# A change to a kernel

A Trainium2 kernel in raw Bass. Each change is traced through the code before it is run; then its result is given, and at the end why.

## The inputs

From the reference program:

~~~python
D_MODEL = 2048
BATCH = 1
SEQ = 128
DEPTH = 1
DEC_BATCH = 1
DEC_SEQ = 128
PAST_LEN = 128
GRID_W = 64
NORM_EPS = 1e-6
M_HEADS = 4
M_QK = 128
M_V = 256
M_CHUNK = 64
M_QK_W = M_HEADS * M_QK
M_V_W = M_HEADS * M_V
M_GATES = 4 * M_HEADS
A_HEADS = 16
A_KV = 4
A_GROUP = A_HEADS // A_KV
A_HD = 64
A_Q_W = A_HEADS * A_HD
A_KV_W = A_KV * A_HD
WINDOW = 128
ROPE_THETA = 10000.0
D_FF = 5632
N_MOD = 9
IN_SIZES = (M_QK_W, M_QK_W, M_V_W, M_V_W, M_GATES, A_Q_W, A_KV_W, A_KV_W, D_MODEL, D_MODEL)
IN_COLS = 2 * M_QK_W + 2 * M_V_W + M_GATES + A_Q_W + 2 * A_KV_W + 2 * D_MODEL
kernel_name = 'hybrid_mlstm_swa_flow_step'
~~~

The reference program's inputs, by name, type and shape:

~~~text
x_prompt: float32 [1, 128, 2048]
x_sample: float32 [1, 128, 2048]
cache_attn_k: float32 [1, 1, 128, 4, 64]
cache_attn_v: float32 [1, 1, 128, 4, 64]
state_mlstm_C: float32 [1, 1, 2, 4, 256, 128]
state_mlstm_n: float32 [1, 1, 2, 4, 128]
state_mlstm_m: float32 [1, 1, 2, 4]
c: float32 [1, 2048]
c_ctx: float32 [2048]
ada_w: float32 [1, 2048, 18432]
ada_b: float32 [1, 18432]
norm_ffn1_w: float32 [1, 2048]
ffn1_wi: float32 [1, 2048, 11264]
ffn1_wo: float32 [1, 5632, 2048]
norm_mix_w: float32 [1, 2048]
w_in: float32 [1, 2048, 8720]
mlstm_gate_b: float32 [1, 16]
mlstm_norm_w: float32 [1, 1024]
attn_q_norm_w: float32 [1, 64]
attn_k_norm_w: float32 [1, 64]
attn_sink: float32 [1, 16]
w_proj_m: float32 [1, 1024, 2048]
w_proj_a: float32 [1, 1024, 2048]
w_out: float32 [1, 2048, 2048]
norm_ffn2_w: float32 [1, 2048]
ffn2_wi: float32 [1, 2048, 11264]
ffn2_wo: float32 [1, 5632, 2048]
~~~

## The kernel

This version passes the check below. Parts that the changes do not touch are left out, as marked.

~~~python
from contextlib import ExitStack
import numpy as np
import concourse.bass as bass
from concourse import mybir
F32 = mybir.dt.float32
F32R = mybir.dt.float32r
ALU = mybir.AluOpType
ACT = mybir.ActivationFunctionType
AX = mybir.AxisListType
P = 128
D = 2048
KD = D // P
GROUPS = 2
CTX, LAT = 0, 1
TOK = GROUPS * P
CH = 512
NCH = D // CH
D_FF = 5632
FCH = D_FF // CH
MH, MQK, MV = 4, 128, 256
AH, AKV, HD = 16, 4, 64
NMOD = 9
EPS = 1e-6
# ... lines 24 to 37 stand in the diff
U_MERGE = U_IN + 8 * ZCH
U_OUT = U_MERGE + 24 * NCH
U_F2 = U_OUT + 8 * NCH
U_END = U_F2 + FFN_UNITS
AHEAD = 3
# ... lines 43 to 50 stand in the diff
    c[:, C_ID:C_ID + P] = s == t
    c[:, C_TRI:C_TRI + P] = s <= t
    c[:, C_TRI + P:C_TRI + 2 * P] = s >= t
    c[:, C_MASK:C_MASK + P] = np.where(s > t, 1e30, 0)
    c[:, C_MASK + P:C_MASK + 2 * P] = np.where(s < t, 1e30, 0)
    nf = HD // 4
    inv = np.float32(10000.0) ** (-np.arange(nf, dtype=np.float32) / np.float32(nf))
    for half, pos in enumerate((np.arange(P) // GRID_W, np.arange(P) % GRID_W)):
        ang = pos.astype(np.float32)[:, None] * inv
        o = half * 2 * nf
        c[:, C_COS + o:C_COS + o + nf] = c[:, C_COS + o + nf:C_COS + o + 2 * nf] = np.cos(ang)
        c[:, C_SIN + o:C_SIN + o + nf] = -np.sin(ang)
        c[:, C_SIN + o + nf:C_SIN + o + 2 * nf] = np.sin(ang)
    for j in range(4):
# ... lines 65 to 71 stand in the diff
        self.eng, self.sem, self.n = eng, sem, 0
    def __call__(self, *instructions):
        for ins in instructions:
            self.n += 1
            ins.then_inc(self.sem, 1)
        self.eng.wait_ge(self.sem, self.n)
def build(nc, I, O):
    ctx = ExitStack()
    with ctx:
        def sem(name):
            return ctx.enter_context(nc.semaphore(name))
# ... lines 83 to 95 left out
        xT_hi = place("xT_hi", [P, KD, TOK], F32R)
        xT_lo = place("xT_lo", [P, KD, TOK], F32R)
        raw_w = place("raw_w", [P, RAW, 4, CH])
        w_hi = place("w_hi", [P, SPL, 2, CH], F32R)
        w_lo = place("w_lo", [P, SPL, 2, CH], F32R)
        cst = place("cst", [P, C_W])
        adacols = place("adacols", [P, NMOD * KD, GROUPS])
# ... lines 103 to 111 left out
        SLOT = top[0]
        acc = place("acc", [P, GROUPS, D])
# ... lines 114 to 119 left out
        Z = place("Z", [P, GROUPS, ZW], at=SLOT)
        SCR = top[0]
        ada_w_sb = place("ada_w_sb", [P, 4, 4, CH])
        AFTER_ADA = top[0]
        gate_bc = place("gate_bc", [P, GROUPS, D], at=SCR + 16384)
# ... lines 125 to 169 left out
        sT = place("sT", [P, 2, MH, P])
        v_wk = place("v_wk", [P, 2, MH, MV], at=SCR + 16480 + 16448)
# ... lines 172 to 185 left out
        ps = nc.alloc_psum_tensor("ps", [P, 8, CH], F32)
# ... lines 187 to 194 left out
        ada_sel_done, ada_cols_done = sem("ada_sel_done"), sem("ada_cols_done")
# ... lines 196 to 198 left out
        gate_rows_ps, gate_rows_ready, gate_stored, gate_landed = (
            sem("gate_rows_ps"), sem("gate_rows_ready"), sem("gate_stored"), sem("gate_landed"))
        norm_ps, xm_ready, xT_hi_ready, xT_lo_ready = sem("norm_ps"), sem("xm_ready"), sem("xT_hi_ready"), sem("xT_lo_ready")
        silu_done, h_done, hT_ps, hT_hi_ready, hT_lo_ready, acc_done = (
            sem("silu_done"), sem("h_done"), sem("hT_ps"), sem("hT_hi_ready"), sem("hT_lo_ready"), sem("acc_done"))
        x_updated = sem("x_updated")
# ... lines 205 to 208 left out
        z_copied, misc_landed = sem("z_copied"), sem("misc_landed")
# ... lines 210 to 217 left out
        qk_ps, mb_ps, decays_ready, sT_ready, sv_ps, sv_copied, inter_ps, inter_added = (
            sem("qk_ps"), sem("mb_ps"), sem("decays_ready"), sem("sT_ready"), sem("sv_ps"), sem("sv_copied"),
            sem("inter_ps"), sem("inter_added"))
# ... lines 221 to 228 stand in the diff
        atT_ps, qT_copied, kT_copied = sem("atT_ps"), sem("qT_copied"), sem("kT_copied")
        score_ps, neg_max_ready, prob_ready, probT_ps, probT_ready, pv_done, sink_exp, ha_ready = (
            sem("score_ps"), sem("neg_max_ready"), sem("prob_ready"), sem("probT_ps"), sem("probT_ready"),
# ... lines 232 to 242 left out
        def _(sp):
            sp.dma_start(cst[:], I["consts"]).then_inc(cst_landed, 16)
            for n, name in enumerate(("c_ctx", "c", "norm_ffn1_w", "norm_mix_w", "norm_ffn2_w")):
                src = I[name].rearrange("(k p) -> k p", p=P) if len(I[name].shape) == 1 else \
                    I[name].rearrange("a (k p) -> (a k) p", p=P)
                sp.dma_start(colrows[16 * n:16 * n + 16, :], src).then_inc(rows_landed, 16)
            sp.wait_ge(ada_used, 8)
            sp.dma_start(x[:, CTX, :], I["x_prompt"][0]).then_inc(x_landed, 16)
            sp.dma_start(x[:, LAT, :], I["x_sample"][0]).then_inc(x_landed, 16)
            sp.wait_ge(ada_used, 4 * ADA_PRE - 4)
            def tile(ts, tx, src):
                at_least(sp, lo_ready, 2 * (ts + tx) - 2 * RAW + 2)
                sp.dma_start(raw_w[:, ts % RAW, :, :], src).then_inc(raw_landed[ts % RAW], 16)
            def rows(w, q):
                return w[0].rearrange("(q k p) n -> q p k n", k=4, p=P)[q]
            def ffn(f, t0):
# ... lines 259 to 263 left out
                def ffn_out(j, ts, tx):
                    src = wo[0].rearrange("(q k p) n -> p q k n", k=4, p=P)
# ... lines 266 to 295 left out
            for n in range(NCH):
                sp.wait_ge(x_updated, 2 * NCH + n + 1)
                for g, name in enumerate(("y_prompt", "y_sample")):
                    sp.dma_start(O[name][0][:, n * CH:(n + 1) * CH], x[:, g, n * CH:(n + 1) * CH]).then_inc(out_landed, 16)
# ... lines 300 to 303 left out
        def _(pool):
            pool.memset(acc[:], 0.0).then_inc(acc_done, 1)
            pool.wait_ge(ada_used, 4 * ADA_PRE + 4)
            def all_rows(ap, n):
                return ap.broadcast_to([P, n])
            pool.dma_start(wg_raw[:], I["w_in"][0].rearrange("(k p) n -> p k n", p=P)[:, :, IN_GATES:IN_GATES + NG]).then_inc(wg_landed, 16)
            for dst, src in (
                    (gateb[:], all_rows(I["mlstm_gate_b"], NG)),
                    (cache_k[:], I["cache_attn_k"][0, 0].rearrange("s k d -> s (k d)")),
                    (cache_v[:], I["cache_attn_v"][0, 0].rearrange("s k d -> s (k d)")),
                    (m_normw[:], all_rows(I["mlstm_norm_w"], MH * MV)),
# ... lines 315 to 320 left out
                pool.dma_start(dst, src).then_inc(misc_landed, 16)
# ... lines 322 to 325 left out
            def gate_load(r):
                for g in range(GROUPS):
                    row = gate_dram[r].rearrange("(a k) g p -> g a k p", a=1)[g]
                    pool.dma_start(gate_bc[:, g, :].rearrange("q (k p) -> q k p", p=P),
# ... lines 330 to 336 stand in the diff
            gate_load(0)
            pool.wait_ge(z_copied, 6)
            for g in range(GROUPS):
# ... lines 340 to 346 stand in the diff
            pool.dma_start(c_raw[:], I["state_mlstm_C"][0, 0].rearrange("d h (a p) k -> p (d h a) k", p=P)).then_inc(c_landed, 16)
            chain = Chain(pool, pool_chain)
            HN = AH + AKV
            pool.wait_ge(qk_rinv, 1)
            for g in range(GROUPS):
                z = Z[:, g, ZAQ:ZAV].rearrange("p (h d) -> p h d", d=HD)
                chain(pool.tensor_tensor(z, z, stat[:, 2, HN * g:HN * (g + 1)].unsqueeze(2).to_broadcast([P, HN, HD]), ALU.mult))
                for n, (h0, h1) in enumerate(((0, AH), (AH, HN))):
                    ins = pool.tensor_tensor(z[:, h0:h1], z[:, h0:h1], qk_w[:, n:n + 1, :].to_broadcast([P, h1 - h0, HD]), ALU.mult)
                    chain(ins)
            pool.dma_start(O["new_attn_k"][0, 0].rearrange("s k d -> s (k d)"), Z[:, CTX, ZAK:ZAV]).then_inc(kv_stored, 16)
            pool.dma_start(O["new_attn_v"][0, 0].rearrange("s k d -> s (k d)"), Z[:, CTX, ZAV:ZW]).then_inc(kv_stored, 16)
            sin = cst[:, C_SIN:C_SIN + HD].rearrange("p (a x f) -> p a x f", a=2, x=2)
            for h0, h1 in ((0, AH), (AH, HN)):
                n = h1 - h0
                z = Z[:, LAT, ZAQ + h0 * HD:ZAQ + h1 * HD].rearrange("p (h d) -> p h d", d=HD)
                z4, t4 = (t.rearrange("p h (a x f) -> p h a x f", a=2, x=2) for t in (z, head_tmp[:, 0:n, :]))
                for half in range(2):
                    for xx in range(2):
                        chain(pool.tensor_tensor(t4[:, :, half, xx, :], z4[:, :, half, 1 - xx, :],
                                                 sin[:, half, xx, :].unsqueeze(1).to_broadcast([P, n, HD // 4]), ALU.mult))
                chain(pool.tensor_tensor(z, z, cst[:, C_COS:C_COS + HD].unsqueeze(1).to_broadcast([P, n, HD]), ALU.mult))
                ins = pool.tensor_tensor(z, z, head_tmp[:, 0:n, :], ALU.add)
                if h0 == 0:
                    chain(ins)
# ... lines 372 to 375 left out
            pool.wait_ge(state_copied, 3)
            pool.wait_ge(state_copied_act, 2)
            for d in range(2):
# ... lines 379 to 385 stand in the diff
            pool.wait_ge(mix_ready, NCH)
            pool.memset(acc[:], 0.0).then_inc(acc_done, 1)
            pool.wait_ge(units_done, U_OUT)
            pool.wait_ge(gate_stored, 48)
            gate_load(1)
            pool.wait_ge(x_updated, 2 * NCH)
            gate_load(2)
        @blk.tensor
        def _(pe):
# ... lines 395 to 403 left out
            def ada_sel(c):
                pe.wait_ge(ada_rows_done, c + 1)
                at_least(pe, ada_cols_done, c)
                for b in range(4):
                    mm = pe.matmul(ps[32 * b:32 * b + 32, 7, 0:P], cst[:, C_SEL:C_SEL + 32],
# ... lines 409 to 422 left out
            def unit(us, ux, hi, lo, kb, banks, first, last):
                pe.wait_ge(lo_ready, us + ux + 1)
                slot = us % SPL
                for kk in range(2):
                    for g in range(GROUPS):
                        a_hi = hi[:, kb + kk, g * P:(g + 1) * P]
                        a_lo = lo[:, kb + kk, g * P:(g + 1) * P]
                        out = ps[:, banks + g, :]
# ... lines 431 to 434 left out
            def x_chunk(us, ux, banks, between=None, stage=None):
                for k in range(8):
                    if stage is not None:
                        pe.wait_ge(xT_lo_ready, 8 * stage + max(k + 1, 2))
                    unit(us + k, ux, xT_hi, xT_lo, 2 * k, banks, k == 0, k == 7)
                    if between:
                        between(k)
            def gate_T(vecs):
                for n, vec in enumerate(vecs):
                    mm = pe.transpose(ps[0:2 * KD, 7, n * P:(n + 1) * P],
                                      adacols[:, vec * KD:(vec + 1) * KD, :].rearrange("p k g -> p (k g)"), ident)
                mm.then_inc(gate_rows_ps, 1)
            def ffn(f, u0, stage):
                def ffn_in(i, us, ux, ada=None):
                    def g_between(k):
                        if ada is not None:
                            if k == 0:
                                ada_acc(ada)
                            if k == 2:
# ... lines 454 to 464 stand in the diff
                    first = isinstance(i, int)
                    if not first:
                        pe.wait_ge(silu_done, FCH * f + i)
                    x_chunk(us, ux, 0, g_between, stage if first else None)
                    if not first:
                        pe.wait_ge(h_done, FCH * f + i)
                        pe.wait_ge(acc_done, 45 * f + 4 * i - 3)
                    x_chunk(us + 8, ux, 2, u_between)
                def ffn_out(j, us, ux, epilogue=False):
                    for n in range(NCH):
                        banks = 4 if n % 2 == 0 else 2
                        if n == 0:
                            pe.wait_ge(hT_lo_ready, FCH * f + j + 1)
                        elif n == 1:
                            if epilogue:
                                pe.wait_ge(acc_done, 45 * f + 4 * j + 1)
                            else:
                                pe.wait_ge(h_done, FCH * f + j + 2)
                        else:
                            pe.wait_ge(acc_done, 45 * f + 4 * j + n)
                        for k in range(2):
                            unit(us + 2 * n + k, ux, hT_hi, hT_lo, 2 * k, banks, k == 0, k == 1)
                def h_transposes(i):
                    pe.wait_ge(h_done, FCH * f + i + 1)
                    if not isinstance(i, int):
                        pe.wait_ge(acc_done, 45 * f + 4 * i)
# ... lines 491 to 495 left out
                ffn_in(0, u0, 0)
                h_transposes(0)
                with pe.Fori(1, FCH) as i:
# ... lines 499 to 507 stand in the diff
            pe.transpose(ps[:, 0, 0:80], colrows[:, :], cst[0:80, C_ID:C_ID + 80]).then_inc(cols_ps, 1)
            pe.wait_ge(cond_silu, 1)
            for c in range(ADA_PRE):
# ... lines 511 to 515 left out
            pe.wait_ge(ada_cols_done, ADA_PRE)
# ... lines 517 to 519 left out
            def z_pair(c, ux):
                for m in range(2):
                    at_least(pe, z_copied, c + m - 1)
                    def between(k):
                        if k == 3:
                            ada_acc(c + m + 4 * G2 + 8)
                        if k == 5:
                            ada_sel(c + m + 4 * G2 + 8)
                        if k == 6:
                            ada_T(c + m + 4 * G2 + 8)
# ... lines 530 to 532 left out
            for k in range(KD):
                for half, xT in enumerate((xT_hi, xT_lo)):
                    mm = pe.matmul(ps[0:2 * NG, 4, 0:TOK], wg[:, k, :, :].rearrange("p a n -> p (a n)"), xT[:, k, :],
# ... lines 536 to 544 left out
            pe.wait_ge(ada_cols_done, NMOD * 4)
            gate_T((G2, G3))
            pe.wait_ge(z_copied, 7)
# ... lines 548 to 555 left out
            pe.wait_ge(z_copied, ZCH)
# ... lines 557 to 562 left out
            pe.transpose(ps[:, 4, 0:40], scan[1][:, P // 2:P // 2 + P], cst[0:40, C_ID:C_ID + 40]).then_inc(mT_ps, 1)
# ... lines 564 to 577 left out
            for g in range(GROUPS):
                for hd in range(MH):
                    mm = pe.matmul(ps[:, g, hd * P:(hd + 1) * P], qkT[:, 2 + g, hd, :], qkT[:, g, hd, :],
# ... lines 581 to 583 left out
            pe.transpose(ps[:, 6, 0:2 * MH], n0_rows[:], cst[0:2 * MH, C_ID:C_ID + 2 * MH]).then_inc(CT_ps, 1)
            pe.wait_ge(CT_copied, 3)
            pe.wait_ge(CT_copied_act, 2)
            def m_rows(i):
                d, g = i // 2, i % 2
                at_least(pe, decays_ready, i - 1)
                for hd in range(MH):
                    out = ps[:, 2 + i % 2, hd * P:(hd + 1) * P]
                    pe.matmul(out, ident, cst[:, C_MASK + d * P:C_MASK + (d + 1) * P], start=True, stop=False)
                    mm = pe.matmul(out, mcol[:, d, g * MH + hd:g * MH + hd + 1].to_broadcast([P, P]), ident,
                                   start=False, stop=True)
                mm.then_inc(mb_ps, 1)
            def sv(i):
                d, g = i // 2, i % 2
                pe.wait_ge(sT_ready, i + 1)
# ... lines 599 to 608 stand in the diff
                if i:
                    sv(i - 1)
            for n in range(2 * MH):
                d, hd = n // MH, n % MH
                at_least(pe, inter_added, n - 1)
                pe.matmul(ps[:, 6 + n % 2, 0:MV + 1], qkT[:, LAT, hd, :], CT[:, n, :], start=True, stop=True).then_inc(inter_ps, 1)
            pe.wait_ge(v_wk_ready, 2)
            pe.wait_ge(sv_copied, 16)
            for n in range(4):
                for j in range(4):
                    d, hd, a = n // 2, 2 * (n % 2) + j // 2, j % 2
                    mm = pe.matmul(ps[:, 2 + n, j * P:(j + 1) * P], v_wk[:, d, hd, a * P:(a + 1) * P],
                                   Z[:, CTX, ZK + hd * MQK:ZK + (hd + 1) * MQK], start=True, stop=True)
                mm.then_inc(state_ps, 1)
            for hd in range(MH):
                mm = pe.matmul(ps[0:2, 0, hd * P:(hd + 1) * P], wk[:, hd, :], Z[:, CTX, ZK + hd * MQK:ZK + (hd + 1) * MQK],
# ... lines 625 to 629 left out
            for n in range(4):
                g = n // 2
                for j in range(4):
                    o = ZAQ + (4 * (n % 2) + j) * P
                    mm = pe.transpose(ps[:, n, j * P:(j + 1) * P], Z[:, g, o:o + P], ident)
# ... lines 635 to 657 left out
            def values(i):
# ... lines 659 to 661 left out
                for c in range(4 if i < 4 else 2):
                    hd = 4 * i + c if i < 4 else 2 * (i - 4) + c
                    out = ps[:, 4 + hd // 8, (hd % 8) * HD:(hd % 8 + 1) * HD]
                    v = ZAV + hd // 4 * HD
                    if i < 4:
                        mm = pe.matmul(out, probT[:, i % 2, c * P:(c + 1) * P], Z[:, CTX, v:v + HD], start=True, stop=True)
                    else:
                        o = 2 * c * P
                        pe.matmul(out, probT[:, i % 2, o:o + P], Z[:, LAT, v:v + HD], start=True, stop=False)
# ... lines 671 to 682 left out
            def blocks_T(at, done):
                for j in range(8):
                    for b in range(2):
                        for g in range(GROUPS):
                            mm = pe.transpose(ps[:, j, b * TOK + g * P:b * TOK + (g + 1) * P], at(g, 2 * j + b), ident)
# ... lines 688 to 694 stand in the diff
                at_least(pe, sgm_ready, n)
                x_chunk(U_MERGE, ux, 0)
                at_least(pe, sga_ready, n)
# ... lines 698 to 708 left out
            blocks_T(lambda g, k: mix[:, g, k * P:(k + 1) * P], mixT_ps)
            for n in range(NCH):
                if n >= 2:
                    pe.wait_ge(x_updated, NCH + n - 1)
# ... lines 713 to 719 left out
        def _(act):
            chain = Chain(act, act_chain)
            def split(us, ux, n=1):
                if isinstance(ux, int) and us + ux >= U_END:
                    return
                slot = (us // 2) % RAW
                if us % 2 == 0:
                    act.wait_ge(raw_landed[slot], 16 * (us // 2 // RAW + 1) + ux * 2)
                at_least(act, units_done, us + ux - SPL + 1)
                half = us % 2
                act.copy(w_hi[:, us % SPL, :, :], raw_w[:, slot, 2 * half:2 * half + 2, :]).then_inc(hi_ready, 1)
            def ada_load(c, par, tiles=range(4)):
                src = I["ada_b"][0:1, bass.ds(c * CH, CH)].broadcast_to([GROUPS, CH])
                if 0 in tiles:
                    at_least(act, ada_rows_done, c - 1)
                    act.dma_start(ada_bias[0:GROUPS, par, :], src).then_inc(bias_landed[par], 16)
                for q in tiles:
                    w = I["ada_w"][0].rearrange("(q k p) n -> q p k n", k=4, p=P)[q]
                    at_least(act, ada_used, 4 * c + q - 3)
                    act.dma_start(ada_w_sb[:, q, :, :], w[:, :, bass.ds(c * CH, CH)]).then_inc(ada_landed[q], 16)
# ... lines 740 to 764 left out
            def ffn(f, u0):
                def hT_hi_of(i):
                    act.wait_ge(hT_ps, FCH * f + i + 1)
                    act.copy(hT_hi[:].rearrange("p (a b) t -> p a (b t)", a=2), ps[:, 4:6, :]).then_inc(hT_hi_ready, 1)
                def ffn_in(i, us, ux, ada=None, last=False):
                    first = isinstance(i, int) and i == 0
                    for k in range(16):
# ... lines 772 to 778 left out
                        if k == 7:
                            act.wait_ge(units_done, us + ux + 8)
                            if not first:
                                act.wait_ge(h_done, FCH * f + i)
# ... lines 783 to 791 left out
                for k in range(8):
                    split(u0 + 16 + 24 * (FCH - 1) + k + AHEAD, 0)
                    if k == 0:
                        hT_hi_of(FCH - 1)
                        act.wait_ge(h_done, FCH * f + FCH)
# ... lines 797 to 801 left out
            act.activation(ctile[:, :, 0:GROUPS].rearrange("p k g -> p g k"),
                           ps[:, 0, 0:GROUPS * KD].rearrange("p (g k) -> p g k", g=GROUPS),
# ... lines 804 to 810 left out
            for c in range(6, ADA_PRE):
                ada_load(c, c % 2)
            for u in range(AHEAD):
                split(u, 0)
            ada_load(ADA_PRE, 0)
# ... lines 816 to 820 left out
            ada_load(ADA_PRE + 2 * (FCH - 1), 0, range(2, 4))
# ... lines 822 to 824 left out
            def z_pair(c, ux, last=False):
                for m in range(2):
                    for k in range(8):
                        split(U_IN + 8 * m + k + AHEAD, ux)
                        if k == 4 and not (last and m):
# ... lines 830 to 837 stand in the diff
                split(U_IN + 64 + k + AHEAD, 0)
            act.wait_ge(units_done, U_MERGE)
            act.copy(Z[:, :, ZW - CH:ZW], ps[:, 0:2, :]).then_inc(z_copied, 1)
            act.wait_ge(absf_ready, 1)
            chain(act.activation(exp_negm[:], absf[:], ACT.Exp, scale=-1.0))
# ... lines 843 to 853 left out
            for n in range(2):
                act.wait_ge(CT_ps, n + 1)
                act.copy(CT[:, 2 * n:2 * n + 2, 0:MV], ps[:, 2 + n, :].rearrange("p (a v) -> p a v", a=2)).then_inc(CT_copied_act, 1)
            def decays_of(i):
# ... lines 858 to 860 left out
                for hd in range(MH):
                    ins = act.activation(decays[:, i % 2, hd, :], ps[:, 2 + i % 2, hd * P:(hd + 1) * P], ACT.Exp,
                                         bias=apad[:, d, g * MH + hd:g * MH + hd + 1], scale=-1.0)
                ins.then_inc(decays_ready, 1)
            def sv_copy(i):
                if i == 0:
                    act.wait_ge(CT_ps, 4)
                for hd in range(MH):
                    n = 4 * i + hd
                    act.wait_ge(sv_ps, n + 1)
                    act.copy(num[:, n, :], ps[:, 4 + n % 2, 0:MV + 1]).then_inc(sv_copied, 1)
# ... lines 872 to 878 left out
                act.wait_ge(inter_added, 8)
                act.copy(c_new[:, 0, 4 * n:4 * n + 4, :].rearrange("p a k -> p (a k)"), ps[:, 2 + n, :]).then_inc(state_copied_act, 1)
            act.wait_ge(den_ready, 1)
# ... lines 882 to 888 stand in the diff
            act.activation(hstat[:, 2, :], hstat[:, 1, :], ACT.Sqrt).then_inc(h_root, 1)
            for n in range(4):
                act.wait_ge(atT_ps, n + 1)
# ... lines 892 to 910 left out
            def merge(n, ux):
                for k in range(24):
                    split(U_MERGE + k + AHEAD, ux)
                    if k == 7:
                        act.wait_ge(units_done, U_MERGE + 8 + ux)
                        at_least(act, mix_ready, n)
                        act.activation(sgm[:], ps[:, 0:2, :], ACT.Sigmoid).then_inc(sgm_ready, 1)
                    if k == 15:
                        act.wait_ge(units_done, U_MERGE + 16 + ux)
                        act.activation(sga[:], ps[:, 2:4, :], ACT.Sigmoid).then_inc(sga_ready, 1)
# ... lines 921 to 933 left out
        def _(dve):
            chain = Chain(dve, dve_chain)
            def split(us, ux):
                if isinstance(ux, int) and us + ux >= U_END:
                    return
                slot, half = (us // 2) % RAW, us % 2
                dve.wait_ge(hi_ready, us + ux + 1)
                dve.tensor_tensor(w_lo[:, us % SPL, :, :], raw_w[:, slot, 2 * half:2 * half + 2, :],
                                  w_hi[:, us % SPL, :, :].bitcast(F32), ALU.subtract).then_inc(lo_ready, 1)
            def ada_rows(c, par, uses):
# ... lines 944 to 946 left out
                dve.tensor_tensor(ada_rows_sb[:], ps[:, 6, :], ada_bias[:, par, :], ALU.add).then_inc(ada_rows_done, 1)
            def gates_copy(vecs, n):
                dve.wait_ge(gate_rows_ps, n)
                dve.tensor_copy(gate_rows[:, 0:len(vecs), :], ps[0:2 * KD, 7, 0:P * len(vecs)].rearrange("k (v p) -> k v p", p=P)
                                ).then_inc(gate_rows_ready, 1)
# ... lines 952 to 954 left out
            def ada_cols(c):
                dve.wait_ge(ada_T_done, c + 1)
                dve.tensor_copy(adacols[:, bass.ds(4 * c, 4), :],
                                ps[:, 7, P:2 * P].rearrange("p (b x) -> p b x", x=32)[:, :, 0:GROUPS]).then_inc(ada_cols_done, 1)
            def scale(s, sc):
                dve.wait_ge(ada_cols_done, 4 * (sc + 1))
                dve.scalar_tensor_tensor(
                    acol[:], adacols[:, sc * KD:(sc + 1) * KD, :], 1.0,
                    normw[:, s, :].unsqueeze(2).to_broadcast([P, KD, GROUPS]), ALU.add, ALU.mult).then_inc(acol_ready, 1)
            def rms(s):
                dve.wait_ge(sumsq_ready, 2 * NCH * (s + 1))
                chain(dve.tensor_reduce(small[:, 8:10], small[:, 0:8].rearrange("p (g n) -> p g n", g=GROUPS), AX.X, ALU.add))
                dve.tensor_scalar(small[:, 10:12], small[:, 8:10], 1.0 / D, EPS, ALU.mult, ALU.add).then_inc(var_ready, 1)
                dve.wait_ge(root_ready, s + 1)
                chain(dve.reciprocal(small[:, 14:16], small[:, 12:14]))
                for g in range(GROUPS):
                    ins = dve.tensor_scalar(diag[:, g, :], ident, small[:, 14 + g:15 + g], None, ALU.mult)
                ins.then_inc(diag_ready, 1)
            def norm(s, sh):
                dve.wait_ge(acol_ready, s + 1)
                def modulate(j):
                    dve.wait_ge(norm_ps, 8 * s + j + 1)
                    for b in range(2):
                        for g in range(GROUPS):
                            k = 2 * j + b
                            ins = dve.tensor_scalar(xm[:, k, g * P:(g + 1) * P], ps[:, j, b * TOK + g * P:b * TOK + (g + 1) * P],
                                                    acol[:, k, g:g + 1], adacols[:, sh * KD + k, g:g + 1], ALU.mult, ALU.add)
                    ins.then_inc(xm_ready, 1)
                def low(j):
                    dve.wait_ge(xT_hi_ready, 8 * s + j + 1)
                    dve.tensor_tensor(xT_lo[:, 2 * j:2 * j + 2, :], xm[:, 2 * j:2 * j + 2, :],
# ... lines 986 to 991 stand in the diff
            def ffn(f, u0):
                def hT_lo_of(i):
                    dve.wait_ge(hT_hi_ready, FCH * f + i + 1)
# ... lines 995 to 997 left out
                def ffn_in(i, us, ux, ada=None):
                    for k in range(16):
                        split(us + k + AHEAD, ux)
                        if k == 0 and not isinstance(i, int):
                            hT_lo_of(i - 1)
                        if ada is not None:
                            if k == 1:
                                ada_rows(ada, 0, 8 * ada + 16)
                            if k == 3:
# ... lines 1007 to 1012 stand in the diff
                                ada_blk(ada + 1)
                        if k == 15:
                            dve.wait_ge(units_done, us + ux + 16)
                            dve.wait_ge(silu_done, FCH * f + i + 1)
                            if not isinstance(i, int):
                                dve.wait_ge(hT_ps, FCH * f + i)
                            dve.tensor_tensor(h[:], sg[:], ps[:, 2:4, :], ALU.mult).then_inc(h_done, 1)
# ... lines 1020 to 1044 stand in the diff
                    ffn_out(i - 1, u0 + 32, (i - 1) * 24)
                ffn_out(FCH - 1, u0 + 16 + 24 * (FCH - 1), 0, True)
            dve.memset(ctile[:], 0.0)
            dve.memset(ada_bias[:], 0.0).then_inc(bias_zeroed, 1)
            dve.memset(m0_row[:], 0.0)
            dve.memset(apad[:], 0.0)
            for t in scan:
                ins = dve.memset(t[:], NEG)
            ins.then_inc(zeroed, 1)
            dve.wait_ge(cols_ps, 1)
            dve.wait_ge(cond_silu, 1)
            chain(dve.tensor_copy(normw[:].rearrange("p s k -> p (s k)"), ps[:, 0, 32:80]))
            for c in range(ADA_PRE):
                ada_rows(c, c % 2, 16 * (c // 2 + 1))
                ada_blk(c)
# ... lines 1060 to 1073 stand in the diff
                for m in range(2):
                    a = c + m + 4 * G2 + 8
                    for k in range(8):
                        split(U_IN + 8 * m + k + AHEAD, ux)
                        if k == 4:
                            ada_rows(a, m, 8 * c + 16 * (2 * G2 + 5))
# ... lines 1080 to 1085 left out
            dve.tensor_copy(gT[:], ps[0:2 * NG, 4, 0:TOK]).then_inc(gT_ready, 1)
            dve.wait_ge(misc_landed, 16 * 11)
            dve.wait_ge(gates_ps, 1)
            chain(dve.tensor_tensor(gates[:], ps[:, 5, 0:GROUPS * NG].rearrange("p (g n) -> p g n", g=GROUPS),
                                    gateb[:].unsqueeze(1).to_broadcast([P, GROUPS, NG]), ALU.add))
# ... lines 1091 to 1093 left out
                return t.rearrange("p d (g h) -> p d g h", g=GROUPS)
            absf_v = absf[:].rearrange("p (d g h) -> p d g h", d=2, g=GROUPS)
            for d in range(2):
                ins = dve.scalar_tensor_tensor(absf_v[:, d], f_pre[:, d], -1.0, f_pre[:, d], ALU.mult, ALU.max)
# ... lines 1098 to 1104 stand in the diff
            def head_squares(g, h0, n):
                z = Zqk[:, g, h0 * HD:(h0 + n) * HD].rearrange("p (h d) -> p h d", d=HD)
                chain(dve.tensor_tensor(head_tmp[:, 0:n, :], z, z, ALU.mult))
                chain(dve.tensor_reduce(stat[:, 0, HN * g + h0:HN * g + h0 + n], head_tmp[:, 0:n, :], AX.X, ALU.add))
            for k in range(8):
                split(U_IN + 64 + k + AHEAD, 0)
                if k in (2, 4):
                    dve.wait_ge(zo_ready, 1)
                    dve.wait_ge(z_copied, 8)
# ... lines 1114 to 1127 left out
            dve.wait_ge(z_copied, ZCH)
            for g in range(GROUPS):
                head_squares(g, AH, AKV)
            dve.tensor_scalar(stat[:, 0, :], stat[:, 0, :], 1.0 / HD, EPS, ALU.mult, ALU.add).then_inc(qk_var, 1)
            chain(dve.tensor_scalar(scan[0][:, H:H + P], ps[0:40, 5, 0:P], m0_row[:, 0:1], None, ALU.max))
            for n in range(7):
                src, dst, s = scan[n % 2], scan[(n + 1) % 2], 1 << n
                for r, to in ((slice(0, 8), -s), (slice(32, 40), s)):
                    dve.tensor_tensor(dst[r, H:H + P], src[r, H:H + P], src[r, H + to:H + to + P], ALU.max).then_inc(scan_done, 1)
# ... lines 1137 to 1141 left out
            dve.reciprocal(stat[:, 2, :], stat[:, 1, :]).then_inc(qk_rinv, 1)
# ... lines 1143 to 1145 left out
            dve.tensor_tensor(mt[:], bcol[:], mcol[:], ALU.add).then_inc(mt_ready, 1)
# ... lines 1147 to 1149 left out
            for n in range(2, 4):
                dve.wait_ge(CT_ps, n + 1)
                dve.tensor_copy(CT[:, 2 * n:2 * n + 2, 0:MV], ps[:, 2 + n, :].rearrange("p (a v) -> p a v", a=2)).then_inc(CT_copied, 1)
            dve.wait_ge(CT_ps, 5)
            dve.tensor_copy(CT[:, :, MV:MV + 1].rearrange("p n a -> p (n a)"), ps[:, 6, 0:2 * MH]).then_inc(CT_copied, 1)
            dve.wait_ge(exps_ready, 2)
            chain(dve.tensor_scalar(decay[:], decay[:], MQK ** -0.5, None, ALU.mult))
            for i in range(4):
# ... lines 1158 to 1161 left out
                dve.scalar_tensor_tensor(sT[:, i % 2, :, :].rearrange("p h t -> p (h t)"), ps[:, g, :], MQK ** -0.5,
                                         decays[:, i % 2, :, :].rearrange("p h t -> p (h t)"),
                                         ALU.mult, ALU.mult).then_inc(sT_ready, 1)
            for n in range(2 * MH):
                d, hd = n // MH, n % MH
                col = d * GROUPS * MH + MH + hd
                dve.wait_ge(inter_ps, n + 1)
                dve.wait_ge(sv_copied, col + 1)
                dve.scalar_tensor_tensor(num[:, col, :], ps[:, 6 + n % 2, 0:MV + 1], decay[:, d, hd:hd + 1],
                                         num[:, col, :], ALU.mult, ALU.add).then_inc(inter_added, 1)
# ... lines 1172 to 1178 stand in the diff
            dve.wait_ge(exps_ready, 1)
            chain(dve.scalar_tensor_tensor(den[:], den_col, -1.0, den_col, ALU.mult, ALU.max))
            chain(dve.tensor_tensor(den[:], den[:], exp_negm[:], ALU.max))
            dve.reciprocal(den[:], den[:]).then_inc(den_ready, 1)
            for n in range(2):
                dve.wait_ge(state_ps, 3 + n)
                dve.tensor_copy(c_new[:, 1, 4 * n:4 * n + 4, :].rearrange("p a k -> p (a k)"), ps[:, 4 + n, :]).then_inc(state_copied, 1)
            dve.wait_ge(state_ps, 5)
# ... lines 1187 to 1193 stand in the diff
            dve.wait_ge(h_squared, GROUPS * MH)
            dve.tensor_scalar(hstat[:, 1, :], hstat[:, 0, :], 1.0 / MV, EPS, ALU.mult, ALU.add).then_inc(h_var, 1)
# ... lines 1196 to 1203 stand in the diff
            dve.wait_ge(hm_ready, 1)
            for n, src in enumerate((Z[:, CTX, ZAK:ZAV], Z[:, LAT, ZAK:ZAV], cache_k[:])):
                dve.tensor_copy(k_dup[:, n, :, :, :], src.rearrange("p (k d) -> p k d", d=HD).unsqueeze(2).to_broadcast([P, AKV, 2, HD])
                                ).then_inc(k_dup_ready, 1)
            dve.wait_ge(kT_zeroed, 2)
            for n, (dst, o) in enumerate(((kTz_ctx, 0), (kTz_lat, 0), (kTz_lat, P))):
                dve.wait_ge(atT_ps, 5 + n)
                for a in range(2):
                    r = slice(64 * a, 64 * a + 64)
                    ins = dve.tensor_copy(dst[r, :, a, o:o + P], ps[r, n, :].rearrange("p (k s) -> p k s", k=AKV))
                ins.then_inc(kT_copied, 1)
            def maxima(i):
# ... lines 1216 to 1219 left out
                chain(dve.tensor_reduce(mx, ps[:, i % 2, :].rearrange("p (h s) -> p h s", h=heads), AX.X, ALU.max))
                chain(dve.tensor_tensor(mx, mx, sink[:, col % AH:col % AH + heads], ALU.max))
                dve.tensor_scalar(mx, mx, -1.0, None, ALU.mult).then_inc(neg_max_ready, 1)
# ... lines 1223 to 1226 left out
            def normalised(g):
                dve.tensor_tensor(Z[:, g, ZAQ:ZAK].rearrange("p (h d) -> p h d", d=HD),
                                  ps[:, 4:6, :].rearrange("p a (h d) -> p (a h) d", d=HD),
                                  stat[:, 2, 0:AH].unsqueeze(2).to_broadcast([P, AH, HD]), ALU.mult).then_inc(ha_ready, 1)
            def sums(g):
                s = slice(AH * g, AH * (g + 1))
                dve.tensor_tensor(stat[:, 0, 0:AH], sink[:], neg_max[:, s], ALU.add).then_inc(sink_arg, 1)
# ... lines 1234 to 1258 left out
            def merge(n, ux):
                for k in range(24):
                    split(U_MERGE + k + AHEAD, ux)
                    if k == 19:
                        dve.wait_ge(units_done, U_MERGE + 20 + ux)
                        dve.wait_ge(sgm_ready, n + 1)
                        dve.tensor_tensor(sgm[:], sgm[:], ps[:, 4:6, :], ALU.mult).then_inc(gm_used, 1)
                    if k == 23:
                        dve.wait_ge(units_done, U_MERGE + 24 + ux)
                        dve.wait_ge(sga_ready, n + 1)
                        dve.tensor_tensor(sga[:], sga[:], ps[:, 6:8, :], ALU.mult).then_inc(ga_used, 1)
                        dve.wait_ge(ga_used, n + 1)
                        dve.tensor_tensor(mix[:, :, bass.ds(n * CH, CH)], sgm[:], sga[:], ALU.add).then_inc(mix_ready, 1)
# ... lines 1272 to 1275 left out
            for n in range(NCH):
# ... lines 1277 to 1280 left out
                dve.wait_ge(gate_landed, 64)
                chain(dve.tensor_tensor(y_tmp[:], ps[:, 2 * (n % 2):2 * (n % 2) + 2, :], gate_bc[:, :, c], ALU.mult))
                dve.tensor_tensor(x[:, :, c], x[:, :, c], y_tmp[:], ALU.add).then_inc(x_updated, 1)
# ... lines 1284 to 1294 left out
def kernel(**inputs):
# ... lines 1296 to 1299 left out
    for name in INPUTS + ["consts"]:
        a = np.ascontiguousarray(shape_constants() if name == "consts" else inputs[name])
        arrays[f"in_{name}"] = a
        I[name] = nc.dram_tensor(f"in_{name}", a.shape, F32, kind="ExternalInput").ap()
# ... lines 1304 to 1308 left out
~~~

## The check

Each version is built for the chip and then run in the instruction-level simulator with its race detector on. The run must end, and the outputs must be finite and agree with the reference within bounds. A version can fail by a data race, a semaphore race, a deadlock, NaN or inf, wrong values, a read of memory that it has not written, or a refusal by the build. The simulator fills memory that was never written with NaN and refuses most reads of bytes that still belong to an earlier tile.

## Change 1, to the kernel above

~~~diff
--- before.py
+++ after.py
@@ -24,14 +24,16 @@
 GRID_W = 64
 NEG = -3.0e38
 IN_GATES = 2 * MH * MQK + 2 * MH * MV
-ZQ, ZK, ZV, ZO = 0, MH * MQK, 2 * MH * MQK, 2 * MH * MQK + MH * MV
-ZAQ = IN_GATES
+VW = MV + 1
+ZQ, ZK, ZV = 0, MH * MQK, 2 * MH * MQK
+ZO = ZV + MH * VW
+ZAQ = ZO + MH * MV
 ZAK = ZAQ + AH * HD
 ZAV = ZAK + AKV * HD
 ZW = ZAV + AKV * HD
-ZCH = ZW // CH
+ZCH = (ZW - MH) // CH
 NG = 4 * MH
-IN_GM = ZW + NG
+IN_GM = ZCH * CH + NG
 U_F1 = 0
 FFN_UNITS = 16 + (FCH - 1) * 24 + 8
 U_IN = U_F1 + FFN_UNITS
@@ -43,8 +45,8 @@
 RAW, SPL = 4, 4
 SH1, SC1, G1, SH2, SC2, G2, SH3, SC3, G3 = range(NMOD)
 ADA_PRE = 8
-C_ID, C_TRI, C_MASK, C_COS, C_SIN, C_SEL, C_TWO, C_ONE = 0, 128, 384, 640, 704, 768, 800, 816
-C_W = 818
+C_ID, C_TRI, C_MASK, C_COS, C_SIN, C_SEL, C_TWO = 0, 128, 384, 640, 704, 768, 800
+C_W = 816
 def shape_constants():
     c = np.zeros((P, C_W), np.float32)
     s, t = np.arange(P)[:, None], np.arange(P)[None, :]
@@ -65,7 +67,6 @@
         c[32 * j, C_SEL] = c[32 * j + 1, C_SEL + 1] = 1
     for j in range(2 * NG):
         c[j, C_TWO + j % NG] = 1
-    c[:, C_ONE:C_ONE + 2] = 1
     return c
 class Chain:
     def __init__(self, eng, sem):
@@ -221,8 +222,8 @@
         v_wk_ready, state_ps, state_copied, state_copied_act = (
             sem("v_wk_ready"), sem("state_ps"), sem("state_copied"), sem("state_copied_act"))
         h_var, h_root, hm_ready = sem("h_var"), sem("h_root"), sem("hm_ready")
-        zo_ready, qk_rinv, pool_chain, den_ready, fw_ready, h_summed, h_squared = (
-            sem("zo_ready"), sem("qk_rinv"), sem("pool_chain"), sem("den_ready"), sem("fw_ready"),
+        ones_ready, zo_ready, qk_rinv, pool_chain, den_ready, fw_ready, h_summed, h_squared = (
+            sem("ones_ready"), sem("zo_ready"), sem("qk_rinv"), sem("pool_chain"), sem("den_ready"), sem("fw_ready"),
             sem("h_summed"), sem("h_squared"))
         kT_zeroed, qk_var, qk_root, rope_done, k_dup_ready = (
             sem("kT_zeroed"), sem("qk_var"), sem("qk_root"), sem("rope_done"), sem("k_dup_ready"))
@@ -330,7 +331,7 @@
                                    row.broadcast_to([P, KD, P])).then_inc(gate_landed, 16)
             def gate_store(r, at):
                 pool.dma_start(gate_dram[r].rearrange("k g p -> (k g) p"), gate_rows[:, at, :]).then_inc(gate_stored, 16)
-            pool.wait_ge(gate_rows_ready, 1)
+            pool.wait_ge(gate_rows_ready, FCH - 1)
             gate_store(0, 0)
             pool.wait_ge(gate_stored, 16)
             pool.wait_ge(ada_used, 4 * (ADA_PRE + 2 * (FCH - 1)))
@@ -340,7 +341,7 @@
                 zo = Z[:, g, ZO:ZO + MH * MV]
                 ins = pool.tensor_tensor(zo, zo, m_normw[:], ALU.mult)
             ins.then_inc(zo_ready, 1)
-            pool.wait_ge(gate_rows_ready, 2)
+            pool.wait_ge(gate_rows_ready, FCH)
             gate_store(1, 0)
             gate_store(2, 1)
             pool.wait_ge(ada_used, NMOD * KD)
@@ -379,7 +380,7 @@
                 pool.dma_start(O["new_mlstm_C"][0, 0, d].rearrange("h (a p) k -> p (h a) k", p=P),
                                c_new[:, d, :, :]).then_inc(state_stored, 16)
             pool.dma_start(O["new_mlstm_n"][0, 0].rearrange("d h k -> d (h k)"), n_new[:]).then_inc(state_stored, 16)
-            pool.wait_ge(hm_ready, 1)
+            pool.wait_ge(h_squared, GROUPS * MH)
             pool.memset(kTz_ctx[:], 0.0).then_inc(kT_zeroed, 1)
             pool.wait_ge(state_stored, 80)
             pool.memset(kTz_lat[:], 0.0).then_inc(kT_zeroed, 1)
@@ -454,11 +455,15 @@
                                 ada_sel(ada)
                             if k == 4:
                                 ada_T(ada)
+                            if k == 6:
+                                pe.wait_ge(ada_cols_done, ada + 1)
+                                gate_T((G1,))
                     def u_between(k):
                         if ada is not None:
                             if k == 4:
                                 ada_acc(ada + 1)
                             if k == 6:
+                                pe.wait_ge(gate_rows_ready, i)
                                 ada_sel(ada + 1)
                             if k == 7:
                                 ada_T(ada + 1)
@@ -499,9 +504,6 @@
                     ffn_in(i, u0 + 16, (i - 1) * 24, 2 * i + ADA_PRE - 2 if f == 0 else None)
                     ffn_out(i - 1, u0 + 32, (i - 1) * 24)
                     h_transposes(i)
-                if f == 0:
-                    pe.wait_ge(ada_cols_done, ADA_PRE + 2 * (FCH - 1))
-                    gate_T((G1,))
                 ffn_out(FCH - 1, u0 + 16 + 24 * (FCH - 1), 0, True)
             pe.wait_ge(cst_landed, 16)
             pe.wait_ge(rows_landed, 80)
@@ -599,10 +601,9 @@
                 for hd in range(MH):
                     n = 4 * i + hd
                     at_least(pe, sv_copied, n - 1)
-                    pe.matmul(ps[:, 4 + n % 2, 0:MV], sT[:, i % 2, hd, :], Z[:, g, ZV + hd * MV:ZV + (hd + 1) * MV],
-                              start=True, stop=True)
-                    pe.matmul(ps[:, 4 + n % 2, MV:MV + 1], sT[:, i % 2, hd, :], cst[:, C_ONE:C_ONE + 1],
+                    pe.matmul(ps[:, 4 + n % 2, 0:VW], sT[:, i % 2, hd, :], Z[:, g, ZV + hd * VW:ZV + (hd + 1) * VW],
                               start=True, stop=True).then_inc(sv_ps, 1)
+            pe.wait_ge(ones_ready, 1)
             for i in range(5):
                 if i < 4:
                     m_rows(i)
@@ -688,7 +689,7 @@
                     mm.then_inc(done, 1)
             pe.wait_ge(ha_ready, 2)
             pe.wait_ge(hm_ready, 1)
-            blocks_T(lambda g, k: Z[:, g, ZV + k * P:ZV + (k + 1) * P] if k < 8 else Z[:, g, ZAQ + (k - 8) * P:ZAQ + (k - 7) * P],
+            blocks_T(lambda g, k: Z[:, g, ZV + k * P + k // 2:ZV + (k + 1) * P + k // 2] if k < 8 else Z[:, g, ZAQ + (k - 8) * P:ZAQ + (k - 7) * P],
                      hcT_ps)
             pe.wait_ge(hcT_lo_ready, 8)
             def merge(n, ux):
@@ -830,8 +831,15 @@
                             ada_load(c + m + 4 * G2 + 9, 1 - m)
                         if k == 7:
                             act.wait_ge(units_done, U_IN + 8 * m + 8 + ux)
-                            act.activation(Z[:, :, (c + m) * CH:(c + m + 1) * CH], ps[:, 2 * m:2 * m + 2, :],
-                                           ACT.Sigmoid if c == ZO // CH else ACT.Copy).then_inc(z_copied, 1)
+                            src = ps[:, 2 * m:2 * m + 2, :]
+                            if c == ZV // CH:
+                                o = ZV + 2 * m * VW
+                                dst = Z[:, :, o:o + 2 * VW].rearrange("p g (h v) -> p g h v", h=2)[:, :, :, 0:MV]
+                                src = src.rearrange("p g (h v) -> p g h v", h=2)
+                            else:
+                                o = (c + m) * CH + (MH if c > ZV // CH else 0)
+                                dst = Z[:, :, o:o + CH]
+                            act.activation(dst, src, ACT.Sigmoid if c == 4 else ACT.Copy).then_inc(z_copied, 1)
             for c in range(0, 8, 2):
                 z_pair(c, 8 * c, c == 6)
             for k in range(8):
@@ -882,7 +890,7 @@
             for c in range(GROUPS * MH):
                 act.activation(num[:, c, 0:MV], num[:, c, 0:MV], ACT.Copy, scale=den[:, c:c + 1]).then_inc(fw_ready, 1)
             for c in range(GROUPS * MH):
-                g, o = c // MH, ZV + (c % MH) * MV
+                g, o = c // MH, ZV + (c % MH) * VW
                 act.wait_ge(h_summed, c + 1)
                 act.activation(num[:, c, 0:MV], Z[:, g, o:o + MV], ACT.Square, accum_out=hstat[:, 0, c:c + 1]).then_inc(h_squared, 1)
             act.wait_ge(h_var, 1)
@@ -986,6 +994,8 @@
                                       xT_hi[:, 2 * j:2 * j + 2, :].bitcast(F32), ALU.subtract).then_inc(xT_lo_ready, 1)
                 modulate(0)
                 for j in range(8):
+                    if s == 0 and j < AHEAD:
+                        split(j, 0)
                     if j % 2 == 0 and j < 6:
                         modulate(j + 2)
                     low(j)
@@ -1007,6 +1017,8 @@
                                 ada_blk(ada)
                             if k == 5:
                                 ada_cols(ada)
+                            if k == 7:
+                                gates_copy((G1,), i)
                             if k == 13:
                                 ada_rows(ada + 1, 1, 8 * ada + 16)
                             if k == 15:
@@ -1020,25 +1032,33 @@
                             if ada is not None:
                                 ada_cols(ada + 1)
                 def ffn_out(j, us, ux, epilogue=False):
+                    def add_acc(n):
+                        c = slice(n * CH, (n + 1) * CH)
+                        if n == 0:
+                            dve.wait_ge(gate_landed, 32 * (2 * f + 1))
+                            dve.wait_ge(acc_done, 45 * f + 4 * j + 1)
+                        chain(dve.tensor_tensor(acc[:, :, c], acc[:, :, c], gate_bc[:, :, c], ALU.mult))
+                        chain(dve.scalar_tensor_tensor(x[:, :, c], acc[:, :, c], 0.5, x[:, :, c], ALU.mult, ALU.add))
                     for k in range(8):
                         split(us + k + AHEAD, ux)
                         if k == 0 and epilogue:
                             hT_lo_of(j)
-                            if f == 0:
-                                gates_copy((G1,), 1)
+                            for n in range(2):
+                                add_acc(n)
+                        if k in (2, 4) and epilogue:
+                            add_acc(k // 2 + 1)
                         if k % 2:
                             n = k // 2
-                            a = acc[:, :, n * CH:(n + 1) * CH]
+                            c = slice(n * CH, (n + 1) * CH)
+                            banks = 4 if n % 2 == 0 else 2
                             dve.wait_ge(units_done, us + ux + k + 1)
-                            dve.wait_ge(acc_done, 45 * f + 4 * j + n + 1)
-                            banks = 4 if n % 2 == 0 else 2
-                            dve.tensor_tensor(a, a, ps[:, banks:banks + 2, :], ALU.add).then_inc(acc_done, 1)
-                            if epilogue:
-                                xx = x[:, :, n * CH:(n + 1) * CH]
-                                dve.wait_ge(gate_landed, 32 * (2 * f + 1))
+                            if not epilogue:
+                                dve.wait_ge(acc_done, 45 * f + 4 * j + n + 1)
+                                dve.tensor_tensor(acc[:, :, c], acc[:, :, c], ps[:, banks:banks + 2, :], ALU.add).then_inc(acc_done, 1)
+                            else:
+                                dve.tensor_tensor(acc[:, :, c], ps[:, banks:banks + 2, :], gate_bc[:, :, c], ALU.mult).then_inc(acc_done, 1)
                                 dve.wait_ge(acc_done, 45 * f + 4 * j + n + 2)
-                                chain(dve.tensor_tensor(a, a, gate_bc[:, :, n * CH:(n + 1) * CH], ALU.mult))
-                                dve.scalar_tensor_tensor(xx, a, 0.5, xx, ALU.mult, ALU.add).then_inc(x_updated, 1)
+                                dve.scalar_tensor_tensor(x[:, :, c], acc[:, :, c], 0.5, x[:, :, c], ALU.mult, ALU.add).then_inc(x_updated, 1)
                 ffn_in(0, u0, 0)
                 with dve.Fori(1, FCH) as i:
                     ffn_in(i, u0 + 16, (i - 1) * 24, 2 * i + ADA_PRE - 2 if f == 0 else None)
@@ -1060,14 +1080,13 @@
                 ada_cols(c)
                 if c == 5:
                     rms(0)
-            for u in range(AHEAD):
-                split(u, 0)
             scale(0, SC1)
             norm(0, SH1)
             ffn(0, U_F1)
             scale(1, SC2)
             rms(1)
             norm(1, SH2)
+            dve.memset(Z[:, :, ZV:ZO].rearrange("p g (h v) -> p g h v", h=MH)[:, :, :, MV:VW], 1.0).then_inc(ones_ready, 1)
             dve.wait_ge(wg_hi_ready, 1)
             dve.tensor_tensor(wg[:, :, 1, :], wg_raw[:], wg[:, :, 0, :].bitcast(F32), ALU.subtract).then_inc(wg_ready, 1)
             def z_pair(c, ux):
@@ -1098,7 +1117,7 @@
             ins.then_inc(absf_ready, 1)
             with dve.Fori(1, 4) as i:
                 z_pair(2 * i, i * 16)
-            gates_copy((G2, G3), 2)
+            gates_copy((G2, G3), FCH)
             chain(dve.tensor_scalar(qk_w[:, 0, :], qk_w[:, 0, :], HD ** -0.5, None, ALU.mult))
             HN = AH + AKV
             Zqk = Z[:, :, ZAQ:ZAV]
@@ -1172,7 +1191,7 @@
             dve.wait_ge(wk_ready, 1)
             dve.wait_ge(sv_ps, 16)
             for d in range(2):
-                dve.tensor_tensor(v_wk[:, d, :, :], Z[:, CTX, ZV:ZV + MH * MV].rearrange("p (h v) -> p h v", h=MH),
+                dve.tensor_tensor(v_wk[:, d, :, :], Z[:, CTX, ZV:ZO].rearrange("p (h v) -> p h v", h=MH)[:, :, 0:MV],
                                   wk[:, :, d:d + 1].to_broadcast([P, MH, MV]), ALU.mult).then_inc(v_wk_ready, 1)
             den_col = num[:, :, MV:MV + 1].rearrange("p c a -> p (c a)")
             dve.wait_ge(inter_added, 8)
@@ -1187,7 +1206,7 @@
             dve.tensor_copy(n_new[:], ps[0:2, 0, :]).then_inc(state_copied, 1)
             dve.wait_ge(den_ready, 1)
             for c in range(GROUPS * MH):
-                g, o = c // MH, ZV + (c % MH) * MV
+                g, o = c // MH, ZV + (c % MH) * VW
                 dve.wait_ge(fw_ready, c + 1)
                 dve.scalar_tensor_tensor(Z[:, g, o:o + MV], num[:, 8 + c, 0:MV], den[:, 8 + c:9 + c], num[:, c, 0:MV],
                                          ALU.mult, ALU.add).then_inc(h_summed, 1)
@@ -1196,8 +1215,8 @@
             dve.wait_ge(h_root, 1)
             chain(dve.reciprocal(hstat[:, 3, :], hstat[:, 2, :]))
             for c in range(GROUPS * MH):
-                g, o = c // MH, (c % MH) * MV
-                zh = Z[:, g, ZV + o:ZV + o + MV]
+                g, o, v = c // MH, (c % MH) * MV, ZV + (c % MH) * VW
+                zh = Z[:, g, v:v + MV]
                 ins = dve.scalar_tensor_tensor(zh, zh, hstat[:, 3, c:c + 1], Z[:, g, ZO + o:ZO + o + MV], ALU.mult, ALU.mult)
             ins.then_inc(hm_ready, 1)
             dve.wait_ge(rope_done, 1)
~~~

### Trace

1. The diff, in order.
 - Constants: `VW` = 257, and `ZO`, `ZAQ`, `ZCH` and `IN_GM` are redefined. `C_ONE` goes and `C_W` is 816.
 - Semaphore: `ones_ready`.
 - Pool: `gate_store(0, 0)` waits `gate_rows_ready` at `FCH - 1`, the later stores at `FCH`. The `kTz_ctx` memset waits `h_squared` 8.
 - PE: `gate_T((G1,))` runs in every loop trip at k == 6 (bank 7, `adacols`). `ada_sel(ada + 1)` waits `gate_rows_ready` i. The epilogue's G1 block goes. `sv` is one 257-column matmul. `blocks_T` gets new offsets.
 - ACT: `z_pair` writes V at a pitch of 257; the Square offsets move.
 - DVE: three `split` calls move into `norm`. `gates_copy((G1,), i)` runs per trip. `ffn_out`'s epilogue is rearranged with `add_acc`. A memset writes ones into Z. `v_wk`, the head sum and the `hm` step use the new pitch.

2. Layout. ZV = 1024, ZO = 1024 + 1028 = 2052, ZAQ = 3076, ZAK = 4100, ZAV = 4356, ZW = 4612. ZCH = 4608 // 512 = 9, and IN_GM = 4608 + 16 = 4624, equal to the old 4608 + 16. IN_GATES stays 3072. Z grows by 4 words per group, 32 bytes per partition. The total cannot be formed from the printed lines, and the growth is small.

3. ACT writes of Z. For c = 0 the targets are 0 and 512. For c = 2, `ZV // CH` is 2, so m = 0 writes at 1024 and m = 1 at 1024 + 514, each as two heads of 256 with one word skipped. For c = 4 the targets are 2052 and 2564 with Sigmoid, and for c = 6 they are 3076 and 3588. The last copy, `ZW - CH`, starts at 4100 = ZAK. Every column except the four at pitch offset 256 is covered, and none is covered twice.

4. Who writes word 256 of each V head? `dve.memset(... [:, :, :, MV:VW], 1.0).then_inc(ones_ready, 1)` does, and PE has `pe.wait_ge(ones_ready, 1)` before `sv`. Z shares addresses with `acc`, whose last DVE reader is the first FFN's `scalar_tensor_tensor`, earlier on the strict FIFO DVE queue. The memset also follows the `norm(1, SH2)` waits. Other tensors of that region are in left-out lines. Later writes to V (ACT's `z_pair`, `h_summed`, `zh`) touch 0:MV only, so the ones survive until `sv`.

5. Consumers of the new pitch. `blocks_T` at k = 3 starts at 1024 + 384 + 1 = 1409, and head 1 plus 128 is 1024 + 257 + 128 = 1409. At k = 7 it is 1024 + 896 + 3 = 1923, against 1024 + 771 + 128 = 1923. `v_wk` takes `[:, :, 0:MV]` of a 4 × 257 view, which is 1028 = ZO - ZV. The `sv` output of 257 fp32 columns stays inside one 2 KiB bank, under the 512-column limit that the Trainium skill's PSUM page gives.

6. Epilogue of `ffn_out`, j = 10. The memset gives `acc_done` 1 and ten earlier calls give 40, so 41 is met by `45 * f + 4 * j + 1`. `add_acc(0)` and `add_acc(1)` run at k = 0, `add_acc(2)` at k = 2 and `add_acc(3)` at k = 4. The chunks follow at k = 1, 3, 5 and 7. Both instructions of `add_acc` are chained, so neither `acc` nor `x` is read stale. The PSUM product raises `acc_done` to 42..45, which PE's waits 42 and 43 for n = 2 and 3 need before banks 4 and 2 are reused. The sum 0.5·gate·(acc + ps) is unchanged.

7. Could the epilogue's `gate_landed` wait hang for f = 0? It needs `gate_rows_ready` 10, which now comes from trips i = 1..10, and `ada_used` 4 * 28 = 112. Both come from the loop, not from work behind the wait. In f = 1, 96 is met by six DMAs of 16.

8. Counts of the new gate steps. Trip i raises `gate_rows_ps` to i, DVE waits i at k == 7, and `gate_rows_ready` becomes i. PE waits i before `ada_sel(ada + 1)`, whose bank 7 columns 0:P `gate_T` also wrote, so that reuse is guarded. DVE's `ada_cols(ada)` at k == 5 precedes PE's need at k == 6. After the loop both counts are 10, and `gates_copy((G2, G3), FCH)` waits 11, which the later `gate_T` supplies. No cycle appears.

9. What does the repeated `gate_T((G1,))` read? The call transposes `adacols[:, vec * KD:(vec + 1) * KD, :]`. G1 is 2, so the slice is columns 32..47. `ada_cols(c)` writes `bass.ds(4 * c, 4)`, so these columns come from chunks 8, 9, 10 and 11. The prelude does chunks 0..7, columns 0..31.

 - Trip i = 1: ada = 2·1 + 8 - 2 = 8. The wait is `ada_cols_done` 9, so chunk 8 (columns 32..35) is present. Chunk 9 cannot be: its `ada_sel` is behind `pe.wait_ge(gate_rows_ready, i)`, which follows this very `gate_T`. Columns 36..47 are unwritten.
 - Trip i = 2: ada = 10. Chunks 8..10 are present and columns 44..47 are unwritten.
 - Trip i = 3: ada = 12. All four are present. Trip 10 is also right, and it is the result that pool stores.

10. Does anything else fill columns 36..47 earlier? DVE's opening memsets are `ctile`, `ada_bias`, `m0_row`, `apad` and `scan`. Pool's printed memsets are of `acc`, `kTz_ctx` and `kTz_lat`. `adacols` is placed without `at=`, and its printed writer is `ada_cols`. A few left-out pool and ACT lines cannot be checked, but the removed code waited `ADA_PRE + 2 * (FCH - 1)` = 28 chunks before `gate_T`, so it had no need of a prior fill. The diff adds none.

11. Does the later overwrite excuse it? The final gate values would be finite, since pool waits for count 10. The read itself still happens in trip 1, on every schedule: PE takes never-written SBUF words, NaN in the simulator, into bank 7, and `gates_copy` reads them there.

12. Remaining places. The moved `split(j, 0)` calls wait `hi_ready` 1..3, which ACT's earlier `split(u, 0)` loop supplies. Pool's `h_squared` 8 wait follows ACT's last printed use of `num`; what `kTz_ctx` overlays is in left-out lines. `C_ONE` has no remaining printed use.

13. Weighing. The pitch change, the ones column and the epilogue all trace clean. The one certain fault is the first-trip `gate_T((G1,))`, which reads `adacols` columns 36..47 before any chunk fills them. It does not depend on timing. The forecast is a failure as a read of never-written memory, with NaN on the way as its other face; a pass would need a left-out fill of `adacols` or a check that ignores the discarded rows.

Verdict before the run: it reads memory that it has not written, or goes out of bounds (chance of passing: 14 in 100).

### Result

The version produced NaN or inf.

~~~text
NonfiniteError: ps has 3072 nan elements, 75%
~~~

## Trying a fix

Step 9 of the trace found this fault. The transpose fills `ps[0:32, 7, 0:128]`, 4096 elements; in trip 1 only chunk 8 exists, so 12 of G1's 16 columns, times 2 groups times 128, give the 3072 NaN, 75%. Those columns need finite contents before the loop.

~~~diff
--- before.py
+++ after.py
@@ -1069,4 +1069,5 @@
             dve.memset(m0_row[:], 0.0)
             dve.memset(apad[:], 0.0)
+            dve.memset(adacols[:, G1 * KD:(G1 + 1) * KD, :], 0.0)
             for t in scan:
                 ins = dve.memset(t[:], NEG)
~~~

Trips 1 and 2 now transpose zeros where chunks are missing, and pool still stores trip 10's complete rows. The memset precedes every `ada_cols` on the vector queue, and PE's `ada_cols_done` waits come after it. No count or space total changes. The remaining risk is a second fault that the NaN hid, most likely in an overlay placed in left-out lines, such as `kTz_ctx` or the ones column in Z. A pass is likely. Chance of passing: 84 in 100.

The patched version failed with a data race.

~~~text
RaceCondition: Single-core race (core 0)
WRITE(Z_71) without proper synchronization with prior op READ(xm_70) which is DVE instruction #504, but this WRITE is only synchronized with DVE instructions through #503.
Prior Instruction I-7157 : DVE TensorTensor wait:S[xT_hi_ready]>=13 out=[dt.float32r@xT_lo_51_set+2048:[[4096, 128], [1, 512]]] in=[dt.float32@xm_70_set+2048:[[4096, 128], [1, 512]], dt.float32@xT_hi_50_set+2048:[[4096, 128], [1, 512]]] op=AluOpType.subtract  update:S[xT_lo_ready]++1
Current Instruction I-7164 : DVE Memset out=[dt.float32@Z_71_set+1280:[[9224, 128], [4612, 2], [257, 4]]] mode=Const constant=1065353216  update:S[ones_ready]++1
~~~

### A second try, on top of the first

The NaN of the first try is gone; a second fault that it hid now shows. The current instruction is the ones memset, `Z_71_set+1280`, where 1280 is `ZV + MV`. The prior one is `low(4)` of `norm(1, SH2)`: its wait of 13 is 8 * 1 + 4 + 1, and it reads `xm` from word 2048. The message shows that `xm` shares bytes with Z. Queue order does not finish that read before the memset writes, so step 4's reliance on the FIFO fails. The norm's waits cover ACT's copies, but `low` itself is never awaited by DVE; the change's memset line set this off. A repair must await all eight `low` reads of this norm. Each raises `xT_lo_ready`, which reaches 8 + 8 = 16, so DVE can wait for 16 just before the memset.

~~~diff
--- before.py
+++ after.py
@@ -1088,4 +1088,5 @@
             rms(1)
             norm(1, SH2)
+            dve.wait_ge(xT_lo_ready, 16)
             dve.memset(Z[:, :, ZV:ZO].rearrange("p g (h v) -> p g h v", h=MH)[:, :, :, MV:VW], 1.0).then_inc(ones_ready, 1)
             dve.wait_ge(wg_hi_ready, 1)
~~~

The wait covers instruction #504 and the later `low` reads. It cannot hang, since DVE issued all sixteen subtractions earlier, and the third norm's increments come after it on the same engine, so the count is safe. ACT's reads of `xm` were already awaited through `xT_hi_ready`. What could still fail is a later overlay, such as `kTz_ctx` under the `h_squared` wait, or another tensor beneath Z in left-out lines. Chance of passing: 85 in 100.

The patched version passed the check.

The pass confirms both repairs together; neither ran alone to a pass, and the patched version was not run on a chip. The `adacols` memset only quiets the check, since pool stores the same rows. The wait adds the missing order. "A repair must await all eight" overstates: the message counts DVE through #503 as synchronized. "Queue order does not finish that read" means that the detector does not count it as completion. The NaN in "The NaN of the first try" was that of change 1, before any try.

## Why change 1 failed

The first fault is decided by the checker's rule that never-written memory is NaN, which fails the run when `gates_copy` reads it from `ps`, even where that result is discarded. Before the change, `gate_T((G1,))` stood after the loop, behind a wait for 28 chunks, so all of its columns were filled.

The second is decided by the race detector's rule that issue order on one engine does not order a compute write after an earlier compute read; a semaphore wait, direct or through another engine, or an explicit drain has to. Before the change `sv` took its ones from `cst`, so DVE wrote nothing into Z at that point.

On a chip (not run) the stale words would stay in their own rows of the transpose, `out = in.T @ identity`, and be overwritten, so only the checker objects. The old code waited for 28 chunks first.

The trace in hindsight. The first fault was reached in steps 9 to 11. The run reported it as NaN in `ps`, so step 13's "failure as a read of never-written memory" names the wrong report; NaN was only its "other face".

Step 4 clears the ones memset partly by "earlier on the strict FIFO DVE queue", which is issue order and not completion. Its "also follows the `norm(1, SH2)` waits" misses that `low` still reads `xm` after those waits, with no wait for its own completion. The first try's run showed this as a race, so step 13's "trace clean" was false for the ones column. That `xm` shares bytes with Z came from the message, because its placement is in left-out lines.

Recounted and sound: step 6's 41 and 42..45, step 7's 28, 112 and 96, step 9's columns. Step 10's doubt about an unseen fill of `adacols` is settled: there was none for 36..47.

To carry over. When a one-time step after a loop is moved into every trip and only the last result is used, check for every trip, the first above all, that everything it reads has been written. A PE transpose whose result is discarded still takes the NaN with which this simulator fills never-written memory. When a new write lands in shared bytes, look for a wait, direct or through another engine, that covers every earlier read of those bytes, even one on the same engine.
